# A change to a kernel

A Trainium2 kernel in Tile for eight cores. Each change is traced through the code before it is run; then its result is given, and at the end why.

## The inputs

From the reference program:

~~~python
D_MODEL = 1024
BATCH = 1
SEQ = 512
DEPTH = 1
HGRN_HEADS = 4
HGRN_HEAD_DIM = 128
HGRN_WIDTH = HGRN_HEADS * HGRN_HEAD_DIM
HGRN_CHUNK = 64
FOX_HEADS = 8
FOX_HEAD_DIM = 64
FOX_WIDTH = FOX_HEADS * FOX_HEAD_DIM
FOX_QBLOCK = 128
PEER_HEADS = 8
PEER_DK = 256
PEER_DK_HALF = PEER_DK // 2
N_KEYS = 128
N_EXPERTS = N_KEYS * N_KEYS
PEER_TOPK = 16
PEER_CHUNK = 128
RMS_EPS = 1e-6
_IN_SIZES = (HGRN_WIDTH, HGRN_WIDTH, HGRN_WIDTH, HGRN_WIDTH,
             FOX_WIDTH, FOX_WIDTH, FOX_WIDTH, FOX_HEADS,
             D_MODEL, D_MODEL)
IN_WIDTH = sum(_IN_SIZES)
IN_SPLITS = tuple(int(v) for v in np.cumsum(_IN_SIZES)[:-1])
kernel_name = "hgrn2_fox_gated_peer_block"
_drawn_inputs = setup_float32
def setup_float32(seed: int = 0) -> dict:
    key = jax.random.key(0)
    ks = jax.random.split(key, 16)
    f32 = jnp.float32
    nrm = lambda k, shape, s: jax.random.normal(k, shape, f32) * s
    return {
        "x": nrm(ks[0], (BATCH, SEQ, D_MODEL), 1.0),
        "norm_mix_w": 1.0 + nrm(ks[1], (DEPTH, D_MODEL), 0.02),
        "w_in": nrm(ks[2], (DEPTH, D_MODEL, IN_WIDTH), D_MODEL ** -0.5),
        "hgrn_lb_logits": nrm(ks[3], (DEPTH + 1, HGRN_WIDTH), 0.5),
        "hgrn_norm_w": 1.0 + nrm(ks[4], (DEPTH, HGRN_WIDTH), 0.02),
        "fox_f_bias": 2.0 + nrm(ks[5], (DEPTH, FOX_HEADS), 0.5),
        "w_branch_hgrn": nrm(ks[6], (DEPTH, HGRN_WIDTH, D_MODEL), HGRN_WIDTH ** -0.5),
        "w_branch_fox": nrm(ks[7], (DEPTH, FOX_WIDTH, D_MODEL), FOX_WIDTH ** -0.5),
        "w_out": nrm(ks[8], (DEPTH, D_MODEL, D_MODEL), D_MODEL ** -0.5),
        "norm_ffn_w": 1.0 + nrm(ks[9], (DEPTH, D_MODEL), 0.02),
        "peer_w_q": nrm(ks[10], (DEPTH, D_MODEL, PEER_HEADS * PEER_DK), D_MODEL ** -0.5),
        "peer_sub_keys": nrm(ks[11], (DEPTH, PEER_HEADS, 2, N_KEYS, PEER_DK_HALF), PEER_DK_HALF ** -0.5),
        "peer_u": nrm(ks[12], (DEPTH, N_EXPERTS, D_MODEL), D_MODEL ** -0.5),
        "peer_v": nrm(ks[13], (DEPTH, N_EXPERTS, D_MODEL), 0.5),
        "norm_final_w": 1.0 + nrm(ks[14], (D_MODEL,), 0.02),
    }
def setup_float32(seed=0):
    import zlib
    import numpy as np
    out = dict(_drawn_inputs(seed))
    spreads = {}
    factors = {'hgrn_norm_w': 3.012, 'norm_final_w': 2.874}
    for name, (base, spread) in spreads.items():
        noise = np.random.default_rng([zlib.crc32(name.encode()), seed]).standard_normal(out[name].shape)
        drawn = base * np.exp(spread * noise) if base else spread * noise
        out[name] = __import__('jax').numpy.asarray(drawn.astype(out[name].dtype))
    for name, factor in factors.items():
        out[name] = (out[name] * factor).astype(out[name].dtype)
    return out
def setup_inputs():
    return {k: jnp.asarray(v).astype(jnp.bfloat16) for k, v in setup_float32(0).items()}
~~~

## The kernel

This version passes the check below.

~~~python
import concourse.bass as bass
from concourse import mybir
from concourse.kernels.custom_comms.mesh import (
    tile_mesh_allgather_device,
    tile_mesh_alltoall_device,
    tile_mesh_einops_device,
    tile_mesh_reducescatter_device,
)
BF = mybir.dt.bfloat16
F32 = mybir.dt.float32
U32 = mybir.dt.uint32
A = mybir.AluOpType
AF = mybir.ActivationFunctionType
AX = mybir.AxisListType
RG = [list(range(8))]
ALL = ("core_a", "core_b", "hbm")
NQ = 4
def input_shard_spec():
    return {
        "hgrn_lb_logits": (None, ("core_a", "core_b")),
        "hgrn_norm_w": (None, ALL),
        "fox_f_bias": (None, ALL),
        "peer_w_q": (None, None, ALL),
        "peer_sub_keys": (None, ALL, None, None, None),
        "peer_u": (None, ALL, None),
        "peer_v": (None, ALL, None),
    }
def kernel(tc, ins, outs):
    nc = tc.nc
    V, S, G, PE, SP = nc.vector, nc.scalar, nc.gpsimd, nc.tensor, nc.sync
    pid = SP.partition_id()
    x = ins["x"]
    w_in = ins["w_in"]
    with (
        tc.sbuf_pool(name="keep", bufs=1) as keep,
        tc.psum_pool(name="ps", bufs=1) as ps,
    ):
        def bank(dt=F32, tag="mx"):
            n = 512 if dt == F32 else 1024
            return ps.tile([128, n], dt, tag=tag, name=tag, bufs={"mx": 4, "ut": 2, "v": 2}[tag])
        ident = keep.tile([128, 128], BF, name="ident")
        G.memset(ident[:], 1.0)
        G.affine_select(ident[:], ident[:], pattern=[[-1, 128]], compare_op=A.is_equal, fill=0.0, base=0, channel_multiplier=1)
        epst = keep.tile([128, 1], F32, name="epst")
        V.memset(epst[:], 1e-6)
        mhalf = keep.tile([128, 4], F32, name="mhalf")
        V.memset(mhalf[:], -0.5)
        peer_cm = tc.sbuf_pool(name="mixp", bufs=1)
        mp = peer_cm.__enter__()
        xt = [mp.tile([128, 1024], BF, name=f"x{i}", tag=f"x{i}") for i in range(4)]
        for i in range(4):
            (SP if i % 2 == 0 else S).dma_start(out=xt[i][:], in_=x[0, 128 * i:128 * i + 128, :])
        wnb = mp.tile([128, 1024], BF, name="wnb")
        S.dma_start(out=wnb[:], in_=ins["norm_mix_w"][0:1, :].partition_broadcast(128))
        wst = mp.tile([128, 8, 768], BF, name="wst")
        wv = mp.tile([128, 8, 192], BF, name="wv")
        wff = mp.tile([128, 8, 8], BF, name="wff")
        def wcols(off, n):
            return w_in[0, :, bass.ds(off, n)].rearrange("(k p) c -> p k c", p=128)
        head = (pid // 2) * 128
        par = (pid % 2) * 64
        SP.dma_start(out=wst[:, :, 0:128], in_=wcols(head + 512, 128))
        SP.dma_start(out=wst[:, :, 128:256], in_=wcols(head, 128))
        SP.dma_start(out=wst[:, :, 256:320], in_=wcols(pid * 64 + 2560, 64))
        SP.dma_start(out=wff[:, :, 0:1], in_=wcols(pid + 3584, 1))
        SP.dma_start(out=wst[:, :, 384:448], in_=wcols(pid * 64 + 2048, 64))
        SP.dma_start(out=wst[:, :, 448:512], in_=wcols(pid * 64 + 1536, 64))
        SP.dma_start(out=wv[:, :, 0:64], in_=wcols(head + 1088 - par, 64))
        SP.dma_start(out=wv[:, :, 64:128], in_=wcols(pid * 64 + 1024, 64))
        SP.dma_start(out=wv[:, :, 128:192], in_=wcols(pid * 64 + 3072, 64))
        SP.dma_start(out=wst[:, :, 512:640], in_=wcols(pid * 128 + 3592, 128))
        SP.dma_start(out=wst[:, :, 640:768], in_=wcols(pid * 128 + 4616, 128))
        lbt = mp.tile([128, 2], BF, name="lbt")
        G.dma_start(out=lbt[:], in_=ins["hgrn_lb_logits"].rearrange("a c -> c a"))
        nwt = mp.tile([128, 1], BF, name="nwt")
        G.dma_start(out=nwt[64:128, :], in_=ins["hgrn_norm_w"].rearrange("a c -> c a"))
        fbt = mp.tile([128, 1], BF, name="fbt")
        G.dma_start(out=fbt[64:65, :], in_=ins["fox_f_bias"][:, :])
        wab = mp.tile([128, 8, 1024], BF, name="wab")
        SP.dma_start(out=wab[0:64], in_=ins["w_branch_fox"][0].rearrange("(s p) n -> p s n", p=64))
        SP.dma_start(out=wab[64:128], in_=ins["w_branch_hgrn"][0].rearrange("(s p) n -> p s n", p=64))
        wout = mp.tile([128, 8, 1024], BF, name="wout")
        SP.dma_start(out=wout[:], in_=ins["w_out"][0].rearrange("(k p) n -> p k n", p=128))
        xown = mp.tile([64, 1024], BF, name="xown")
        SP.dma_start(out=xown[:], in_=x[0, bass.ds(pid * 64, 64), :])
        wfb = mp.tile([64, 1024], BF, name="wfb")
        SP.dma_start(out=wfb[:], in_=ins["norm_ffn_w"][0:1, :].partition_broadcast(64))
        wlb = keep.tile([64, 1024], BF, name="wlb")
        SP.dma_start(out=wlb[:], in_=ins["norm_final_w"][:].unsqueeze(0).partition_broadcast(64))
        wq = keep.tile([128, 8, 256], BF, name="wq")
        SP.dma_start(out=wq[:], in_=ins["peer_w_q"][0].rearrange("(k p) n -> p k n", p=128))
        keys = keep.tile([128, 2, 128], BF, name="keys")
        SP.dma_start(out=keys[:], in_=ins["peer_sub_keys"][0, 0].rearrange("a n d -> n a d"))
        ut = keep.tile([128, 8, 2048], BF, name="ut")
        us = []
        for e in range(16):
            u = keep.tile([128, 1024], BF, tag="us", name="us", bufs=8)
            SP.dma_start(out=u[:], in_=ins["peer_u"][0, 128 * e:128 * e + 128, :])
            us.append(u)
        hmask = mp.tile([128, 32], F32, name="hmask")
        G.memset(hmask[:], 1.0)
        for j in range(4):
            G.affine_select(hmask[32 * j:32 * j + 32, :], hmask[32 * j:32 * j + 32, :], pattern=[[1, 32]], compare_op=A.is_ge, fill=0.0, base=0, channel_multiplier=-1)
        fmask = mp.tile([128, 128], BF, name="fmask")
        G.memset(fmask[:], 0.0)
        G.affine_select(fmask[:], fmask[:], pattern=[[-1, 128]], compare_op=A.is_ge, fill=-1e30, base=0, channel_multiplier=1)
        ones = mp.tile([128, 512], BF, name="ones")
        G.memset(ones[:], 1.0)
        onef = mp.tile([128, 128], F32, name="onef")
        G.memset(onef[:], 1.0)
        vblk = mp.tile([128, 4, 4, 128], BF, name="vblk")
        G.memset(vblk[:], 0.0)
        stb = mp.tile([128, 4, 128], BF, name="stb")
        G.memset(stb[:], 0.0)
        xT = mp.tile([128, 8, 512], BF, name="xT")
        ssq = mp.tile([128, 4], F32, name="ssq")
        rst = mp.tile([128, 4], F32, name="rst")
        junk = mp.tile([128, 1024], BF, name="junk")
        for i in range(4):
            S.activation(junk[:], xt[i][:], AF.Square, accum_out=ssq[:, i:i + 1])
            V.tensor_scalar(rst[:, i:i + 1], ssq[:, i:i + 1], 1.0 / 1024, 1e-6, op0=A.mult, op1=A.add)
            G.tensor_tensor(rst[:, i:i + 1], rst[:, i:i + 1], mhalf[:, i:i + 1], op=A.pow)
            V.scalar_tensor_tensor(xt[i][:], xt[i][:], rst[:, i:i + 1], wnb[:], op0=A.mult, op1=A.mult)
            pt = bank(BF)
            for k in range(8):
                PE.transpose(pt[:, 128 * k:128 * k + 128], xt[i][:, 128 * k:128 * k + 128], ident[:])
            V.tensor_copy(xT[:, :, 128 * i:128 * i + 128], pt[:].rearrange("p (k t) -> p k t", k=8))
        def proj(lo, n):
            p = bank()
            for k in range(8):
                PE.matmul(p[0:n, :], lhsT=wst[:, k, lo:lo + n], rhs=xT[:, k, :], start=(k == 0), stop=(k == 7))
            return p
        lb = mp.tile([128, 4], F32, name="lb")
        V.tensor_tensor(lb[:, 0:1], lbt[:, 0:1], lbt[:, 1:2], op=A.subtract)
        S.activation(lb[:, 1:2], lb[:, 0:1], AF.Tanh, scale=0.5)
        V.tensor_scalar(lb[:, 2:3], lb[:, 1:2], 0.25, 0.75, op0=A.mult, op1=A.add)
        V.tensor_scalar(lb[:, 3:4], lb[:, 1:2], -0.25, 0.25, op0=A.mult, op1=A.add)
        lbA, lbB = lb[:, 2:3], lb[:, 3:4]
        nlbB = mp.tile([128, 1], F32, name="nlbB")
        V.tensor_scalar(nlbB[:], lbB, -1.0, None, op0=A.mult)
        thf = mp.tile([128, 512], F32, name="thf")
        pf = proj(0, 128)
        S.activation(thf[:], pf[:], AF.Tanh, scale=0.5)
        pq = proj(128, 128)
        sq = mp.tile([128, 512], BF, name="sq")
        S.activation(sq[:], pq[:], AF.Silu)
        kk = mp.tile([128, 512], BF, name="kk")
        V.tensor_scalar(kk[:], thf[:], nlbB[:], lbB, op0=A.mult, op1=A.add)
        pk = proj(256, 64)
        pff = bank()
        for k in range(8):
            PE.matmul(pff[64:65, :], lhsT=wff[:, k, 0:1], rhs=xT[:, k, :], start=(k == 0), stop=(k == 7))
        fk = mp.tile([64, 512], BF, name="fk")
        S.copy(fk[:], pk[0:64, :])
        zf = mp.tile([128, 4, 512], F32, name="zf")
        V.tensor_scalar(zf[64:65, 0, :], pff[64:65, :], fbt[64:65, :], None, op0=A.add)
        pqg = proj(384, 128)
        fq = mp.tile([64, 512], BF, name="fq")
        S.mul(fq[:], pqg[0:64, :], 0.125)
        sg = mp.tile([128, 512], BF, name="sg")
        S.activation(sg[64:128, :], pqg[64:128, :], AF.Silu)
        vh = mp.tile([128, 4, 128], BF, name="vh")
        vf = mp.tile([128, 4, 64], BF, name="vf")
        for i2 in range(2):
            pv = bank()
            for i in (2 * i2, 2 * i2 + 1):
                o = 192 * (i % 2)
                for k in range(8):
                    PE.matmul(pv[:, o:o + 192], lhsT=xT[:, k, 128 * i:128 * i + 128], rhs=wv[:, k, :], start=(k == 0), stop=(k == 7))
            pv3 = pv[:, 0:384].rearrange("p (i c) -> p i c", i=2)
            S.copy(vh[:, 2 * i2:2 * i2 + 2, :], pv3[:, :, 0:128])
            V.tensor_copy(vf[:, 2 * i2:2 * i2 + 2, :], pv3[:, :, 128:192])
        for j in range(4):
            G.tensor_copy(vblk[32 * j:32 * j + 32, :, j, :], vh[32 * j:32 * j + 32, :, :])
        gab = mp.tile([128, 8, 2, 64], BF, name="gab")
        for g in range(2):
            pg = proj(512 + 128 * g, 128)
            S.activation(gab[:, :, g, :], pg[:].rearrange("p (s t) -> p s t", s=8), AF.Tanh, scale=0.5)
        gr = mp.tile([128, 8, 2, 64], BF, name="gr")
        tile_mesh_alltoall_device(tc, gr[:].rearrange("p s g t -> p s (g t)"), gab[:].rearrange("p s g t -> p s (g t)"), replica_groups=RG)
        lf = mp.tile([128, 512], F32, name="lf", tag="x0")
        S.activation(lf[:], thf[:], AF.Ln, bias=lbA, scale=lbB)
        L = mp.tile([128, 16, 32], F32, name="L", tag="x1")
        V.tensor_tensor_scan(L[:].rearrange("p c t -> p (c t)"), ones[:], lf[:], 0.0, op0=A.mult, op1=A.add)
        Lr = mp.tile([128, 16, 32], F32, name="Lr", tag="x2")
        V.tensor_tensor(Lr[:], L[:], L[:, :, 15:16].to_broadcast([128, 16, 32]), op=A.subtract)
        Lr2 = Lr[:].rearrange("p c t -> p (c t)")
        eq = mp.tile([128, 512], BF, name="eq")
        S.activation(eq[:], Lr2, AF.Exp)
        ek = mp.tile([128, 512], BF, name="ek")
        S.activation(ek[:], Lr2, AF.Exp, scale=-1.0)
        qd = mp.tile([128, 512], BF, name="qd")
        V.tensor_tensor(qd[:], sq[:], eq[:], op=A.mult)
        kd = mp.tile([128, 512], BF, name="kd")
        V.tensor_tensor(kd[:], kk[:], ek[:], op=A.mult)
        Fc = mp.tile([128, 15], F32, name="Fc")
        V.tensor_tensor(Fc[:].unsqueeze(2), L[:, 1:16, 15:16], L[:, 0:15, 15:16], op=A.subtract)
        S.activation(Fc[:], Fc[:], AF.Exp)
        ptk = bank(BF)
        for i in range(4):
            PE.transpose(ptk[:, 128 * i:128 * i + 128], kd[:, 128 * i:128 * i + 128], ident[:])
        kdn = mp.tile([128, 512], BF, name="kdn")
        V.tensor_copy(kdn[:], ptk[:, 0:512])
        psc = bank()
        for i in range(4):
            PE.matmul(psc[:, 128 * i:128 * i + 128], lhsT=kd[:, 128 * i:128 * i + 128], rhs=qd[:, 128 * i:128 * i + 128], start=True, stop=True)
        psc3 = psc[:].rearrange("p (i t) -> p i t", i=4)
        for j in range(4):
            r = slice(32 * j, 32 * j + 32)
            V.tensor_tensor(stb[r, :, 32 * j:32 * j + 32], psc3[r, :, 32 * j:32 * j + 32], hmask[r, :].unsqueeze(1).to_broadcast([32, 4, 32]), op=A.mult)
        Q = [None] * 16
        R = [None] * 16
        for i in range(4):
            pkv = bank()
            PE.matmul(pkv[:], lhsT=kdn[:, 128 * i:128 * i + 128], rhs=vblk[:, i].rearrange("p j v -> p (j v)"), start=True, stop=True)
            for j in range(4):
                c = 4 * i + j
                if c == 15:
                    break
                Q[c] = mp.tile([128, 128], F32, tag="Q", name="Q", bufs=3)
                if c == 0:
                    V.tensor_copy(Q[c][:], pkv[:, 0:128])
                else:
                    V.scalar_tensor_tensor(Q[c][:], Q[c - 1][:], Fc[:, c - 1:c], pkv[:, 128 * j:128 * j + 128], op0=A.mult, op1=A.add)
                R[c + 1] = mp.tile([128, 128], BF, tag="R", name="R", bufs=15)
                S.mul(R[c + 1][:], Q[c][:], Fc[:, c:c + 1])
        po = bank()
        for i in range(4):
            PE.matmul(po[:, 128 * i:128 * i + 128], lhsT=vh[:, i, :], rhs=stb[:, i, :], start=True, stop=False)
            for j in range(4):
                c = 4 * i + j
                if c:
                    PE.matmul(po[:, 32 * c:32 * c + 32], lhsT=R[c][:], rhs=qd[:, 32 * c:32 * c + 32], start=False, stop=(j == 3))
        osq = mp.tile([128, 512], BF, name="osq")
        S.activation(osq[:], po[:], AF.Square)
        pss = bank()
        PE.matmul(pss[:], lhsT=ones[:, 0:128], rhs=osq[:], start=True, stop=True)
        orr = mp.tile([128, 512], F32, name="orr")
        S.activation(orr[64:128], pss[64:128, :], AF.Ln, bias=epst[64:128, :], scale=1.0 / 128)
        S.activation(orr[64:128], orr[64:128], AF.Exp, scale=-0.5)
        ab = mp.tile([128, 8, 64], BF, name="ab")
        ab2 = ab[:].rearrange("p s t -> p (s t)")
        ot = mp.tile([128, 512], F32, name="ot")
        V.tensor_tensor(ot[64:128], po[64:128, :], orr[64:128], op=A.mult)
        V.scalar_tensor_tensor(ab2[64:128], ot[64:128], nwt[64:128, :], sg[64:128, :], op0=A.mult, op1=A.mult)
        z = zf[64:65]
        V.tensor_scalar(z[:, 1, :], z[:, 0, :], -1.0, None, op0=A.mult)
        V.tensor_tensor(z[:, 1, :], z[:, 0, :], z[:, 1, :], op=A.max)
        S.activation(z[:, 1, :], z[:, 1, :], AF.Exp, scale=-1.0)
        S.activation(z[:, 1, :], z[:, 1, :], AF.Ln, bias=1.0)
        V.scalar_tensor_tensor(z[:, 2, :], z[:, 0, :], 0.0, z[:, 1, :], op0=A.min, op1=A.subtract)
        V.tensor_tensor_scan(z[:, 3, :], ones[64:65, :], z[:, 2, :], 0.0, op0=A.mult, op1=A.add)
        pcb = bank()
        PE.matmul(pcb[:], lhsT=onef[64:65, :], rhs=z[:, 3, :], start=True, stop=True)
        cb = mp.tile([128, 512], F32, name="cb", tag="x3")
        S.copy(cb[:], pcb[:])
        mxs = mp.tile([128, 12], F32, name="mxs")
        PT = mp.tile([128, 10, 128], BF, name="PT")
        first = [0, 4, 7, 9]
        for i in range(4):
            n = 128 * (i + 1)
            pS = bank()
            PE.matmul(pS[:, 0:n], lhsT=fq[:, 128 * i:n], rhs=fk[:, 0:n], start=True, stop=False)
            PE.matmul(pS[:, n - 128:n], lhsT=ident[:], rhs=fmask[:], start=False, stop=True)
            sc = mp.tile([128, 512], F32, tag="sc", name="sc", bufs=2)
            V.tensor_tensor(sc[:, 0:n], pS[:, 0:n], cb[:, 0:n], op=A.subtract)
            V.tensor_reduce(mxs[:, i:i + 1], sc[:, 0:n], axis=AX.X, op=A.max, negate=True)
            P = mp.tile([128, 512], BF, tag="P", name="P", bufs=2)
            S.activation(P[:, 0:n], sc[:, 0:n], AF.Exp, bias=mxs[:, i:i + 1], accum_out=mxs[:, 4 + i:5 + i])
            V.reciprocal(mxs[:, 8 + i:9 + i], mxs[:, 4 + i:5 + i])
            V.tensor_scalar(P[:, 0:n], P[:, 0:n], mxs[:, 8 + i:9 + i], None, op0=A.mult)
            ptp = bank(BF)
            for j in range(i + 1):
                PE.transpose(ptp[:, 128 * j:128 * j + 128], P[:, 128 * j:128 * j + 128], ident[:])
            for j in range(i + 1):
                V.tensor_copy(PT[:, first[j] + i - j, :], ptp[:, 128 * j:128 * j + 128])
        pob = bank()
        for j in range(4):
            PE.matmul(pob[0:64, 128 * j:512], lhsT=vf[:, j, :], rhs=PT[:, first[j]:first[j] + 4 - j, :].rearrange("p i t -> p (i t)"), start=(j == 0), stop=(j == 3))
        S.copy(ab2[0:64], pob[0:64, :])
        rab = mp.tile([128, 8, 64], BF, name="rab")
        tile_mesh_alltoall_device(tc, rab[:], ab[:], replica_groups=RG)
        pa, pb = bank(), bank()
        for k in range(8):
            for s in range(8):
                PE.matmul(pa[:, 64 * k:64 * k + 64], lhsT=wab[64:128, s, 128 * k:128 * k + 128], rhs=rab[64:128, s, :], start=(s == 0), stop=(s == 7))
            for s in range(8):
                PE.matmul(pb[:, 64 * k:64 * k + 64], lhsT=wab[0:64, s, 128 * k:128 * k + 128], rhs=rab[0:64, s, :], start=(s == 0), stop=(s == 7))
        m1 = mp.tile([128, 8, 64], BF, name="m1")
        m2 = mp.tile([128, 8, 64], BF, name="m2")
        for hh in range(2):
            ks = slice(4 * hh, 4 * hh + 4)
            cs = slice(256 * hh, 256 * hh + 256)
            V.scalar_tensor_tensor(m1[:, ks, :], gr[:, ks, 0, :], 1.0, pa[:, cs].rearrange("p (k t) -> p k t", k=4), op0=A.add, op1=A.mult)
            V.scalar_tensor_tensor(m2[:, ks, :], gr[:, ks, 1, :], 1.0, pb[:, cs].rearrange("p (k t) -> p k t", k=4), op0=A.add, op1=A.mult)
            V.tensor_tensor(m1[:, ks, :], m1[:, ks, :], m2[:, ks, :], op=A.add)
        h2 = keep.tile([64, 1024], F32, name="h2")
        ph = [bank(), bank()]
        for hh in range(2):
            for k in range(8):
                PE.matmul(ph[hh][0:64, :], lhsT=m1[:, k, :], rhs=wout[:, k, 512 * hh:512 * hh + 512], start=(k == 0), stop=(k == 7))
            V.scalar_tensor_tensor(h2[:, 512 * hh:512 * hh + 512], ph[hh][0:64, :], 0.5, xown[:, 512 * hh:512 * hh + 512], op0=A.mult, op1=A.add)
        st2 = keep.tile([64, 4], F32, name="st2")
        S.activation(junk[0:64, :], h2[:], AF.Square, accum_out=st2[:, 0:1])
        V.tensor_scalar(st2[:, 1:2], st2[:, 0:1], 1.0 / 1024, 1e-6, op0=A.mult, op1=A.add)
        G.tensor_tensor(st2[:, 1:2], st2[:, 1:2], mhalf[0:64, 0:1], op=A.pow)
        xn2 = mp.tile([64, 1024], BF, name="xn2")
        V.scalar_tensor_tensor(xn2[:], h2[:], st2[:, 1:2], wfb[:], op0=A.mult, op1=A.mult)
        pt2 = bank(BF)
        for k in range(8):
            PE.transpose(pt2[:, 64 * k:64 * k + 64], xn2[:, 128 * k:128 * k + 128], ident[0:64, 0:64])
        x2s = mp.tile([128, 512], BF, name="x2s")
        V.tensor_copy(x2s[:], pt2[:, 0:512])
        x2 = keep.tile([128, 8, 512], BF, name="x2")
        tile_mesh_allgather_device(tc, x2[:].rearrange("p k (r t) -> p k r t", r=8), x2s[:].rearrange("p (k t) -> p k t", k=8), "R p k t -> S p k R t", replica_groups=RG)
        ptq = [bank(BF, "ut"), bank(BF, "ut")]
        wqT = keep.tile([128, 2, 1024], BF, name="wqT")
        for p in range(2):
            for k in range(8):
                PE.transpose(ptq[p][:, 128 * k:128 * k + 128], wq[:, k, 128 * p:128 * p + 128], ident[:])
            S.copy(wqT[:, p, :], ptq[p][:])
        pkT = bank(BF, "ut")
        keyT = keep.tile([128, 2, 128], BF, name="keyT")
        for p in range(2):
            PE.transpose(pkT[:, 128 * p:128 * p + 128], keys[:, p, :], ident[:])
        V.tensor_copy(keyT[:].rearrange("p a n -> p (a n)"), pkT[:, 0:256])
        wsc = keep.tile([128, 8, 256], BF, name="wsc")
        for k2 in range(4):
            pw = bank(F32, "ut")
            for kk2 in range(2):
                k = 2 * k2 + kk2
                for p in range(2):
                    PE.matmul(pw[:, 256 * kk2 + 128 * p:256 * kk2 + 128 * p + 128], lhsT=wqT[:, p, 128 * k:128 * k + 128], rhs=keyT[:, p, :], start=True, stop=True)
            S.copy(wsc[:, 2 * k2:2 * k2 + 2, :].rearrange("p k n -> p (k n)"), pw[:])
        for e in range(16):
            pu = bank(BF, "ut")
            for k in range(8):
                PE.transpose(pu[:, 128 * k:128 * k + 128], us[e][:, 128 * k:128 * k + 128], ident[:])
            pu3 = pu[:].rearrange("p (k n) -> p k n", k=8)
            V.tensor_copy(ut[:, 0:4, 128 * e:128 * e + 128], pu3[:, 0:4, :])
            S.copy(ut[:, 4:8, 128 * e:128 * e + 128], pu3[:, 4:8, :])
        peer_cm.__exit__(None, None, None)
        with tc.sbuf_pool(name="peer", bufs=1, reuse_waits="tile") as pp:
            iot = pp.tile([128, 128, 16], BF, name="iot")
            G.iota(iot[:], pattern=[[1, 128], [0, 16]], base=0, channel_multiplier=0, allow_small_or_imprecise_dtypes=True)
            iob = pp.tile([128, 16], F32, name="iob")
            G.iota(iob[:], pattern=[[1, 16]], base=0, channel_multiplier=0, allow_small_or_imprecise_dtypes=True)
            vt = pp.tile([128, 16, 1024], BF, name="vt")
            for e4 in range(4):
                SP.dma_start(out=vt[:, 4 * e4:4 * e4 + 4, :], in_=ins["peer_v"][0, 512 * e4:512 * e4 + 512, :].rearrange("(a p) d -> p a d", p=128))
            cidx = [None] * NQ
            def topk(q):
                pss2 = bank(F32, "ut")
                for k in range(8):
                    PE.matmul(pss2[:, 0:256], lhsT=x2[:, k, q::4], rhs=wsc[:, k, :], start=(k == 0), stop=(k == 7))
                s0 = pp.tile([128, 2, 128], F32, tag="s0", name="s0", bufs=2)
                S.copy(s0[:].rearrange("p a n -> p (a n)"), pss2[:, 0:256])
                s1 = pp.tile([128, 2, 128], F32, tag="s1", name="s1", bufs=1)
                vv = pp.tile([128, 2, 16], F32, tag="vv", name="vv", bufs=2)
                ix = pp.tile([128, 2, 16], U32, tag="ix", name="ix", bufs=2)
                for p in range(2):
                    V.max(vv[:, p, 0:8], s0[:, p, :])
                    V.max_index(ix[:, p, 0:8], vv[:, p, 0:8], s0[:, p, :])
                    V.match_replace(s1[:, p, :], vv[:, p, 0:8], s0[:, p, :], -3e38)
                    V.max(vv[:, p, 8:16], s1[:, p, :])
                    V.max_index(ix[:, p, 8:16], vv[:, p, 8:16], s1[:, p, :])
                ixf = pp.tile([128, 2, 16], BF, tag="ixf", name="ixf", bufs=2)
                V.tensor_copy(ixf[:], ix[:])
                ca = pp.tile([128, 16, 16], F32, tag="ca", name="ca", bufs=1)
                V.tensor_tensor(ca[:], vv[:, 0, :].unsqueeze(2).to_broadcast([128, 16, 16]), vv[:, 1:2, :].to_broadcast([128, 16, 16]), op=A.add)
                ca2 = ca[:].rearrange("p a b -> p (a b)")
                cb2 = pp.tile([128, 256], F32, tag="cb2", name="cb2", bufs=1)
                tv = pp.tile([128, 16], F32, tag="tv", name="tv", bufs=2)
                ti = pp.tile([128, 16], U32, tag="ti", name="ti", bufs=2)
                V.max(tv[:, 0:8], ca2)
                V.max_index(ti[:, 0:8], tv[:, 0:8], ca2)
                V.match_replace(cb2[:], tv[:, 0:8], ca2, -3e38)
                V.max(tv[:, 8:16], cb2[:])
                V.max_index(ti[:, 8:16], tv[:, 8:16], cb2[:])
                jk = pp.tile([128, 2, 16], U32, tag="jk", name="jk", bufs=2)
                V.tensor_scalar(jk[:, 0, :], ti[:], 4, None, op0=A.logical_shift_right)
                V.tensor_scalar(jk[:, 1, :], ti[:], 15, None, op0=A.bitwise_and)
                eqt = pp.tile([128, 2, 16, 16], BF, tag="eqt", name="eqt", bufs=1)
                V.tensor_tensor(eqt[:], jk[:].unsqueeze(3).to_broadcast([128, 2, 16, 16]), iob[:].unsqueeze(1).unsqueeze(1).to_broadcast([128, 2, 16, 16]), op=A.is_equal)
                V.tensor_tensor(eqt[:], eqt[:], ixf[:].unsqueeze(2).to_broadcast([128, 2, 16, 16]), op=A.mult)
                co = pp.tile([128, 3, 16], BF, tag="co", name="co", bufs=2)
                with nc.allow_low_precision(reason="exact small integers, one nonzero term each"):
                    V.tensor_reduce(co[:, 0:2, :], eqt[:], axis=AX.X, op=A.add)
                gt = pp.tile([128, 3, 16], F32, tag="gt", name="gt", bufs=2)
                gs = pp.tile([128, 2], F32, tag="gs", name="gs", bufs=2)
                V.tensor_scalar(gt[:, 0, :], tv[:], tv[:, 0:1], None, op0=A.subtract)
                S.activation(gt[:, 0, :], gt[:, 0, :], AF.Tanh, scale=0.5)
                V.tensor_scalar(gt[:, 1, :], gt[:, 0, :], -1.0, 1.0, op0=A.mult, op1=A.add)
                V.reciprocal(gt[:, 1, :], gt[:, 1, :])
                V.scalar_tensor_tensor(gt[:, 2, :], gt[:, 0, :], 1.0, gt[:, 1, :], op0=A.add, op1=A.mult)
                V.tensor_reduce(gs[:, 0:1], gt[:, 2, :], axis=AX.X, op=A.add)
                V.reciprocal(gs[:, 1:2], gs[:, 0:1])
                V.tensor_scalar(co[:, 2, :], gt[:, 2, :], gs[:, 1:2], None, op0=A.mult)
                rc = pp.tile([16, 8, 48], BF, tag="rc", name="rc", bufs=2)
                tile_mesh_einops_device(tc, rc[:], co[:].rearrange("p a b -> p (a b)"), rearrange="R (S i) c -> S i R c", replica_groups=RG, stream="idx")
                cidx[q] = rc
            grt = [None] * NQ
            def gates(q):
                rc = cidx[q]
                rt = pp.tile([16, 3, 128], BF, tag="rt", name="rt", bufs=2)
                V.tensor_copy(rt[:].rearrange("p v (r k) -> p r v k", r=8), rc[:].rearrange("p r (v k) -> p r v k", v=3))
                pti = bank(BF, "ut")
                for v in range(3):
                    PE.transpose(pti[:, 16 * v:16 * v + 16], rt[:, v, :], ident[0:16, 0:16])
                it = pp.tile([128, 3, 16], BF, tag="it", name="it", bufs=2)
                V.tensor_copy(it[:].rearrange("p v i -> p (v i)"), pti[:, 0:48])
                oq = pp.tile([128, 128, 16], BF, tag="oq", name="oq", bufs=2)
                op_ = pp.tile([128, 128, 16], BF, tag="op", name="op", bufs=2)
                V.tensor_tensor(oq[:], iot[:], it[:, 1:2, :].to_broadcast([128, 128, 16]), op=A.is_equal)
                V.tensor_tensor(op_[:], iot[:], it[:, 0:1, :].to_broadcast([128, 128, 16]), op=A.is_equal)
                V.tensor_tensor(op_[:], op_[:], it[:, 2:3, :].to_broadcast([128, 128, 16]), op=A.mult)
                gsd = pp.tile([128, 8, 16, 16], BF, tag="gsd", name="gsd", bufs=2)
                for t4 in range(4):
                    pg = bank(F32, "ut")
                    for t in range(4):
                        i = 4 * t4 + t
                        PE.matmul(pg[:, 128 * t:128 * t + 128], lhsT=oq[:, :, i], rhs=op_[:, :, i], start=True, stop=True)
                    S.copy(gsd[:, :, :, 4 * t4:4 * t4 + 4].rearrange("p s a t -> p (s a) t"), pg[:].rearrange("p (t e) -> p e t", t=4))
                gq = pp.tile([128, 8, 256], BF, tag="gq", name="gq", bufs=NQ)
                tile_mesh_alltoall_device(tc, gq[:], gsd[:].rearrange("p s a t -> p s (a t)"), replica_groups=RG, stream="g")
                grt[q] = gq
            at = pp.tile([128, 16, 4, 128], BF, name="at", tag="at")
            def upart(es):
                for e in es:
                    pu = bank()
                    for k in range(8):
                        PE.matmul(pu[:], lhsT=ut[:, k, 128 * e:128 * e + 128], rhs=x2[:, k, :], start=(k == 0), stop=(k == 7))
                    S.activation(at[:, e].rearrange("p q m -> p m q"), pu[:].rearrange("p (m q) -> p m q", q=4), AF.Gelu)
            yr = pp.tile([64, 1024], BF, name="yr")
            def vpart(q):
                wt = pp.tile([128, 16, 8, 16], BF, tag="wt", name="wt", bufs=2)
                V.tensor_tensor(wt[:], at[:, :, q, :].rearrange("p a (r t) -> p a r t", r=8), grt[q][:].rearrange("p r (a t) -> p a r t", a=16), op=A.mult)
                ys = pp.tile([128, 1024], BF, tag="ys", name="ys", bufs=2)
                for hh in range(2):
                    py = bank(F32, "v")
                    for e in range(16):
                        PE.matmul(py[:], lhsT=wt[:, e].rearrange("p r t -> p (r t)"), rhs=vt[:, e, 512 * hh:512 * hh + 512], start=(e == 0), stop=(e == 15))
                    (S.copy if hh == 0 else V.tensor_copy)(ys[:, 512 * hh:512 * hh + 512], py[:])
                tile_mesh_reducescatter_device(tc, yr[q::4, :], ys[:], "R (S t) n -> S t n", replica_groups=RG)
            for q in range(NQ):
                topk(q)
                upart(range(4 * q, 4 * q + 4))
                if q:
                    gates(q - 1)
            gates(NQ - 1)
            for q in range(NQ):
                vpart(q)
            V.tensor_tensor(h2[:], h2[:], yr[:], op=A.add)
            jk2 = pp.tile([64, 1024], BF, name="jk2")
            S.activation(jk2[:], h2[:], AF.Square, accum_out=st2[:, 2:3])
            V.tensor_scalar(st2[:, 3:4], st2[:, 2:3], 1.0 / 1024, 1e-6, op0=A.mult, op1=A.add)
            G.tensor_tensor(st2[:, 3:4], st2[:, 3:4], mhalf[0:64, 0:1], op=A.pow)
            yo = pp.tile([64, 1024], BF, name="yo")
            V.scalar_tensor_tensor(yo[:], h2[:], st2[:, 3:4], wlb[:], op0=A.mult, op1=A.mult)
            ya = pp.tile([64, 8, 1024], BF, name="ya", tag="at")
            tile_mesh_allgather_device(tc, ya[:], yo[:], "R p f -> S p R f", replica_groups=RG)
            SP.dma_start(out=outs[0][0].rearrange("(r p) d -> p r d", r=8), in_=ya[:])
~~~

## The check

Each version is built for the chip and then run in the instruction-level simulator with its race detector on. The run must end, and the outputs must be finite and agree with the reference within bounds. A version can fail by a data race, a semaphore race, a deadlock, NaN or inf, wrong values, a read of memory that it has not written, or a refusal by the build. The simulator fills memory that was never written with NaN and refuses most reads of bytes that still belong to an earlier tile. Tile gives a tile its slot at its first write; tiles of one tag take their slots in the order in which the code first writes them, while other ready work may be reordered; a deadlock over slots is found when the kernel is built.

## Change 1, to the kernel above

~~~diff
--- before.py
+++ after.py
@@ -30,6 +30,8 @@
     V, S, G, PE, SP = nc.vector, nc.scalar, nc.gpsimd, nc.tensor, nc.sync
     pid = SP.partition_id()
     x = ins["x"]
+    def after_dep(inst, before):
+        tc.add_manual_dep(inst.ins, before.ins.name, mybir.DependencyInfo(mybir.DependencyClass.Sync, mybir.DependencyReason.DATA))
     w_in = ins["w_in"]
     with (
         tc.sbuf_pool(name="keep", bufs=1) as keep,
@@ -43,6 +45,10 @@
         G.affine_select(ident[:], ident[:], pattern=[[-1, 128]], compare_op=A.is_equal, fill=0.0, base=0, channel_multiplier=1)
         epst = keep.tile([128, 1], F32, name="epst")
         V.memset(epst[:], 1e-6)
+        blk = keep.tile([128, 128], F32, name="blk")
+        G.memset(blk[:], 1.0)
+        G.affine_select(blk[:].rearrange("p (g j) -> p g j", j=8), blk[:].rearrange("p (g j) -> p g j", j=8), pattern=[[-8, 16], [0, 8]], compare_op=A.is_ge, fill=0.0, base=0, channel_multiplier=1)
+        G.affine_select(blk[:].rearrange("p (g j) -> p g j", j=8), blk[:].rearrange("p (g j) -> p g j", j=8), pattern=[[8, 16], [0, 8]], compare_op=A.is_ge, fill=0.0, base=7, channel_multiplier=-1)
         mhalf = keep.tile([128, 4], F32, name="mhalf")
         V.memset(mhalf[:], -0.5)
         peer_cm = tc.sbuf_pool(name="mixp", bufs=1)
@@ -82,11 +88,13 @@
         wout = mp.tile([128, 8, 1024], BF, name="wout")
         SP.dma_start(out=wout[:], in_=ins["w_out"][0].rearrange("(k p) n -> p k n", p=128))
         xown = mp.tile([64, 1024], BF, name="xown")
-        SP.dma_start(out=xown[:], in_=x[0, bass.ds(pid * 64, 64), :])
+        for q in range(NQ):
+            SP.dma_start(out=xown[q::4, :], in_=x[0, bass.ds(pid * 64 + 16 * q, 16), :])
         wfb = mp.tile([64, 1024], BF, name="wfb")
         SP.dma_start(out=wfb[:], in_=ins["norm_ffn_w"][0:1, :].partition_broadcast(64))
-        wlb = keep.tile([64, 1024], BF, name="wlb")
-        SP.dma_start(out=wlb[:], in_=ins["norm_final_w"][:].unsqueeze(0).partition_broadcast(64))
+        wlb = keep.tile([128, 128], BF, name="wlb")
+        for t in range(16):
+            S.dma_start(out=wlb[8 * t:8 * t + 8, :], in_=ins["norm_final_w"].rearrange("(b n) -> b n", b=8))
         wq = keep.tile([128, 8, 256], BF, name="wq")
         SP.dma_start(out=wq[:], in_=ins["peer_w_q"][0].rearrange("(k p) n -> p k n", p=128))
         keys = keep.tile([128, 2, 128], BF, name="keys")
@@ -158,7 +166,7 @@
         fq = mp.tile([64, 512], BF, name="fq")
         S.mul(fq[:], pqg[0:64, :], 0.125)
         sg = mp.tile([128, 512], BF, name="sg")
-        S.activation(sg[64:128, :], pqg[64:128, :], AF.Silu)
+        S.activation(sg[64:128, :].rearrange("p (s t q) -> p s q t", s=8, q=4), pqg[64:128, :].rearrange("p (s q t) -> p s q t", s=8, q=4), AF.Silu)
         vh = mp.tile([128, 4, 128], BF, name="vh")
         vf = mp.tile([128, 4, 64], BF, name="vf")
         for i2 in range(2):
@@ -175,7 +183,7 @@
         gab = mp.tile([128, 8, 2, 64], BF, name="gab")
         for g in range(2):
             pg = proj(512 + 128 * g, 128)
-            S.activation(gab[:, :, g, :], pg[:].rearrange("p (s t) -> p s t", s=8), AF.Tanh, scale=0.5)
+            S.activation(gab[:, :, g, :].rearrange("p s (t q) -> p s q t", q=4), pg[:].rearrange("p (s q t) -> p s q t", s=8, q=4), AF.Tanh, scale=0.5)
         gr = mp.tile([128, 8, 2, 64], BF, name="gr")
         tile_mesh_alltoall_device(tc, gr[:].rearrange("p s g t -> p s (g t)"), gab[:].rearrange("p s g t -> p s (g t)"), replica_groups=RG)
         lf = mp.tile([128, 512], F32, name="lf", tag="x0")
@@ -239,10 +247,12 @@
         S.activation(orr[64:128], pss[64:128, :], AF.Ln, bias=epst[64:128, :], scale=1.0 / 128)
         S.activation(orr[64:128], orr[64:128], AF.Exp, scale=-0.5)
         ab = mp.tile([128, 8, 64], BF, name="ab")
-        ab2 = ab[:].rearrange("p s t -> p (s t)")
+        ab4 = ab[:].rearrange("p s (t q) -> p s q t", q=4)
+        def perm(ap):
+            return ap.rearrange("p (s q t) -> p s q t", s=8, q=4)
         ot = mp.tile([128, 512], F32, name="ot")
-        V.tensor_tensor(ot[64:128], po[64:128, :], orr[64:128], op=A.mult)
-        V.scalar_tensor_tensor(ab2[64:128], ot[64:128], nwt[64:128, :], sg[64:128, :], op0=A.mult, op1=A.mult)
+        V.tensor_tensor(ot[64:128].rearrange("p (s t q) -> p s q t", s=8, q=4), perm(po[64:128, :]), perm(orr[64:128]), op=A.mult)
+        V.scalar_tensor_tensor(ab[64:128].rearrange("p s t -> p (s t)"), ot[64:128], nwt[64:128, :], sg[64:128, :], op0=A.mult, op1=A.mult)
         z = zf[64:65]
         V.tensor_scalar(z[:, 1, :], z[:, 0, :], -1.0, None, op0=A.mult)
         V.tensor_tensor(z[:, 1, :], z[:, 0, :], z[:, 1, :], op=A.max)
@@ -250,7 +260,7 @@
         S.activation(z[:, 1, :], z[:, 1, :], AF.Ln, bias=1.0)
         V.scalar_tensor_tensor(z[:, 2, :], z[:, 0, :], 0.0, z[:, 1, :], op0=A.min, op1=A.subtract)
         V.tensor_tensor_scan(z[:, 3, :], ones[64:65, :], z[:, 2, :], 0.0, op0=A.mult, op1=A.add)
-        pcb = bank()
+        pcb = bank(F32, "v")
         PE.matmul(pcb[:], lhsT=onef[64:65, :], rhs=z[:, 3, :], start=True, stop=True)
         cb = mp.tile([128, 512], F32, name="cb", tag="x3")
         S.copy(cb[:], pcb[:])
@@ -259,7 +269,7 @@
         first = [0, 4, 7, 9]
         for i in range(4):
             n = 128 * (i + 1)
-            pS = bank()
+            pS = bank(F32, "v")
             PE.matmul(pS[:, 0:n], lhsT=fq[:, 128 * i:n], rhs=fk[:, 0:n], start=True, stop=False)
             PE.matmul(pS[:, n - 128:n], lhsT=ident[:], rhs=fmask[:], start=False, stop=True)
             sc = mp.tile([128, 512], F32, tag="sc", name="sc", bufs=2)
@@ -269,15 +279,15 @@
             S.activation(P[:, 0:n], sc[:, 0:n], AF.Exp, bias=mxs[:, i:i + 1], accum_out=mxs[:, 4 + i:5 + i])
             V.reciprocal(mxs[:, 8 + i:9 + i], mxs[:, 4 + i:5 + i])
             V.tensor_scalar(P[:, 0:n], P[:, 0:n], mxs[:, 8 + i:9 + i], None, op0=A.mult)
-            ptp = bank(BF)
+            ptp = bank(BF, "v")
             for j in range(i + 1):
                 PE.transpose(ptp[:, 128 * j:128 * j + 128], P[:, 128 * j:128 * j + 128], ident[:])
             for j in range(i + 1):
                 V.tensor_copy(PT[:, first[j] + i - j, :], ptp[:, 128 * j:128 * j + 128])
-        pob = bank()
+        pob = bank(F32, "v")
         for j in range(4):
             PE.matmul(pob[0:64, 128 * j:512], lhsT=vf[:, j, :], rhs=PT[:, first[j]:first[j] + 4 - j, :].rearrange("p i t -> p (i t)"), start=(j == 0), stop=(j == 3))
-        S.copy(ab2[0:64], pob[0:64, :])
+        S.copy(ab4[0:64], perm(pob[0:64, :]))
         rab = mp.tile([128, 8, 64], BF, name="rab")
         tile_mesh_alltoall_device(tc, rab[:], ab[:], replica_groups=RG)
         pa, pb = bank(), bank()
@@ -304,6 +314,8 @@
         S.activation(junk[0:64, :], h2[:], AF.Square, accum_out=st2[:, 0:1])
         V.tensor_scalar(st2[:, 1:2], st2[:, 0:1], 1.0 / 1024, 1e-6, op0=A.mult, op1=A.add)
         G.tensor_tensor(st2[:, 1:2], st2[:, 1:2], mhalf[0:64, 0:1], op=A.pow)
+        h2d = nc.dram_tensor("h2d", [NQ, 16, 1024], F32)
+        h2c = [keep.tile([128, 128], F32, name=f"h2c{q}") for q in range(NQ)]
         xn2 = mp.tile([64, 1024], BF, name="xn2")
         V.scalar_tensor_tensor(xn2[:], h2[:], st2[:, 1:2], wfb[:], op0=A.mult, op1=A.mult)
         pt2 = bank(BF)
@@ -345,16 +357,26 @@
             G.iota(iot[:], pattern=[[1, 128], [0, 16]], base=0, channel_multiplier=0, allow_small_or_imprecise_dtypes=True)
             iob = pp.tile([128, 16], F32, name="iob")
             G.iota(iob[:], pattern=[[1, 16]], base=0, channel_multiplier=0, allow_small_or_imprecise_dtypes=True)
+            s0a = pp.tile([128, NQ, 256], F32, name="s0a")
+            for q2 in range(2):
+                pss2 = bank()
+                for q in (2 * q2, 2 * q2 + 1):
+                    for k in range(8):
+                        mm = PE.matmul(pss2[:, 256 * (q % 2):256 * (q % 2) + 256], lhsT=x2[:, k, q::4], rhs=wsc[:, k, :], start=(k == 0), stop=(k == 7))
+                        first_mm = mm if q + k == 0 else first_mm
+                S.copy(s0a[:, 2 * q2:2 * q2 + 2, :].rearrange("p a n -> p (a n)"), pss2[:])
             vt = pp.tile([128, 16, 1024], BF, name="vt")
             for e4 in range(4):
-                SP.dma_start(out=vt[:, 4 * e4:4 * e4 + 4, :], in_=ins["peer_v"][0, 512 * e4:512 * e4 + 512, :].rearrange("(a p) d -> p a d", p=128))
+                d = SP.dma_start(out=vt[:, 4 * e4:4 * e4 + 4, :], in_=ins["peer_v"][0, 512 * e4:512 * e4 + 512, :].rearrange("(a p) d -> p a d", p=128))
+                after_dep(d, first_mm)
+            for q in range(NQ):
+                d = SP.dma_start(out=h2d[q], in_=h2[q::4, :])
+                after_dep(d, first_mm)
+            for q in range(NQ):
+                S.dma_start(out=h2c[q][:], in_=h2d[q].rearrange("t (b n) -> (t b) n", b=8))
             cidx = [None] * NQ
             def topk(q):
-                pss2 = bank(F32, "ut")
-                for k in range(8):
-                    PE.matmul(pss2[:, 0:256], lhsT=x2[:, k, q::4], rhs=wsc[:, k, :], start=(k == 0), stop=(k == 7))
-                s0 = pp.tile([128, 2, 128], F32, tag="s0", name="s0", bufs=2)
-                S.copy(s0[:].rearrange("p a n -> p (a n)"), pss2[:, 0:256])
+                s0 = s0a[:, q].rearrange("p (a n) -> p a n", a=2)
                 s1 = pp.tile([128, 2, 128], F32, tag="s1", name="s1", bufs=1)
                 vv = pp.tile([128, 2, 16], F32, tag="vv", name="vv", bufs=2)
                 ix = pp.tile([128, 2, 16], U32, tag="ix", name="ix", bufs=2)
@@ -431,32 +453,55 @@
                     for k in range(8):
                         PE.matmul(pu[:], lhsT=ut[:, k, 128 * e:128 * e + 128], rhs=x2[:, k, :], start=(k == 0), stop=(k == 7))
                     S.activation(at[:, e].rearrange("p q m -> p m q"), pu[:].rearrange("p (m q) -> p m q", q=4), AF.Gelu)
-            yr = pp.tile([64, 1024], BF, name="yr")
-            def vpart(q):
+            def weigh(q):
                 wt = pp.tile([128, 16, 8, 16], BF, tag="wt", name="wt", bufs=2)
                 V.tensor_tensor(wt[:], at[:, :, q, :].rearrange("p a (r t) -> p a r t", r=8), grt[q][:].rearrange("p r (a t) -> p a r t", a=16), op=A.mult)
+                return wt
+            def vpart(q, wt):
                 ys = pp.tile([128, 1024], BF, tag="ys", name="ys", bufs=2)
                 for hh in range(2):
                     py = bank(F32, "v")
                     for e in range(16):
                         PE.matmul(py[:], lhsT=wt[:, e].rearrange("p r t -> p (r t)"), rhs=vt[:, e, 512 * hh:512 * hh + 512], start=(e == 0), stop=(e == 15))
                     (S.copy if hh == 0 else V.tensor_copy)(ys[:, 512 * hh:512 * hh + 512], py[:])
-                tile_mesh_reducescatter_device(tc, yr[q::4, :], ys[:], "R (S t) n -> S t n", replica_groups=RG)
-            for q in range(NQ):
-                topk(q)
-                upart(range(4 * q, 4 * q + 4))
-                if q:
-                    gates(q - 1)
-            gates(NQ - 1)
-            for q in range(NQ):
-                vpart(q)
-            V.tensor_tensor(h2[:], h2[:], yr[:], op=A.add)
-            jk2 = pp.tile([64, 1024], BF, name="jk2")
-            S.activation(jk2[:], h2[:], AF.Square, accum_out=st2[:, 2:3])
-            V.tensor_scalar(st2[:, 3:4], st2[:, 2:3], 1.0 / 1024, 1e-6, op0=A.mult, op1=A.add)
-            G.tensor_tensor(st2[:, 3:4], st2[:, 3:4], mhalf[0:64, 0:1], op=A.pow)
-            yo = pp.tile([64, 1024], BF, name="yo")
-            V.scalar_tensor_tensor(yo[:], h2[:], st2[:, 3:4], wlb[:], op0=A.mult, op1=A.mult)
-            ya = pp.tile([64, 8, 1024], BF, name="ya", tag="at")
-            tile_mesh_allgather_device(tc, ya[:], yo[:], "R p f -> S p R f", replica_groups=RG)
-            SP.dma_start(out=outs[0][0].rearrange("(r p) d -> p r d", r=8), in_=ya[:])
+                yr = pp.tile([128, 128], BF, tag="yr", name="yr", bufs=2)
+                tile_mesh_reducescatter_device(tc, yr[:], ys[:], "R (S t) (b n) -> S (t b) n", {"b": 8}, replica_groups=RG)
+                return yr
+            def finish(q, yr):
+                V.tensor_tensor(h2c[q][:], h2c[q][:], yr[:], op=A.add)
+                jk2 = pp.tile([128, 128], BF, tag="jk2", name="jk2", bufs=2)
+                st3 = pp.tile([128, 3], F32, tag="st3", name="st3", bufs=2)
+                S.activation(jk2[:], h2c[q][:], AF.Square, accum_out=st3[:, 0:1])
+                prs = bank()
+                PE.matmul(prs[:, 0:1], lhsT=blk[:], rhs=st3[:, 0:1], start=True, stop=True)
+                V.tensor_scalar(st3[:, 1:2], prs[:, 0:1], 1.0 / 1024, 1e-6, op0=A.mult, op1=A.add)
+                G.tensor_tensor(st3[:, 2:3], st3[:, 1:2], mhalf[:, 0:1], op=A.pow)
+                yo = pp.tile([128, 128], BF, tag="yo", name="yo", bufs=2)
+                V.scalar_tensor_tensor(yo[:], h2c[q][:], st3[:, 2:3], wlb[:], op0=A.mult, op1=A.mult)
+                ya = pp.tile([128, 8, 128], BF, tag="ya", name="ya", bufs=2)
+                tile_mesh_allgather_device(tc, ya[:], yo[:], "R p f -> S p R f", replica_groups=RG, stream="ag")
+                SP.dma_start(out=outs[0][0].rearrange("(r q t) (b n) -> q (t b) r n", r=8, q=4, b=8)[q], in_=ya[:])
+            ys = [None] * NQ
+            topk(0)
+            upart(range(0, 5))
+            topk(1)
+            gates(0)
+            upart(range(5, 10))
+            topk(2)
+            gates(1)
+            upart(range(10, 16))
+            w0 = weigh(0)
+            topk(3)
+            y0 = vpart(0, w0)
+            gates(2)
+            w1 = weigh(1)
+            y1 = vpart(1, w1)
+            gates(3)
+            w2 = weigh(2)
+            y2 = vpart(2, w2)
+            finish(0, y0)
+            w3 = weigh(3)
+            finish(1, y1)
+            y3 = vpart(3, w3)
+            finish(2, y2)
+            finish(3, y3)
~~~

### Trace

1. The diff, hunk by hunk.
 - `after_dep` wraps `tc.add_manual_dep`.
 - `blk`, a 128x128 F32 block mask, is added to `keep`.
 - `xown` is loaded by four DMAs into `xown[q::4]`. `wlb` becomes [128,128], loaded by 16 DMAs.
 - `sg`, `gab`, `ot` and `ab` get a permuted token order.
 - `pcb`, `pS`, `ptp`, `pob` move to PSUM tag "v".
 - `h2d` (DRAM) and four `h2c` tiles appear.
 - `s0a` replaces the per-q `s0`, in "mx" banks. The `vt` and `h2d` DMAs get manual edges.
 - `vpart` splits into `weigh`, `vpart` and `finish`. `yr`, `yo`, `ya` change shape, and the loop becomes a written-out sequence.

2. Does `blk` hold the right groups? The first select keeps p - 8g >= 0, the second 8g - p + 7 >= 0. For g=0, p is 0..7; for g=9, 72..79; for g=15, 120..127. `PE.matmul(prs[:, 0:1], lhsT=blk[:], rhs=st3[:, 0:1]` therefore gives each partition the sum over its eight partitions. Both operands are F32, and the output is one column of an "mx" bank with `start=True`. V reads that column; the pow on G touches only SBUF.

3. Is the token order the same everywhere? `xown[q::4]` takes rows `pid * 64 + 16 * q` onward, so slot 4t+q holds token 16q+t: q=0 fills 0,4,..,60 and q=3 fills 3,7,..,63, all 64 rows. `gab[..."p s (t q) -> p s q t"]` reads input column 16q+t into 4t+q. `sg` and `ot` do the same within each s block of 64, so their contiguous product into `ab` matches. `ab4` does it for the fox half. Attention and recurrence run before this, in natural order. All agree.

4. Are the permuted operands legal? `ot`, `po`, `orr` have three free dims, 8x4x16, and start at partition 64. Only `orr` is an SBUF tensor input there. The next operation has `ot`, `sg` and `nwt`, all starting at 64, so there is no mixed start quadrant. The passing `eqt` product also has three free dims.

5. Can tag "v" lock with two slots? Write order is pcb, pS0, ptp0, pS1, ptp1, ..., pS3, ptp3, pob. pcb ends at the copy to `cb`. pS0 ends at its subtraction. ptp0 needs P0, made from `sc`, so it holds nothing pS0 needs. pS1 can follow into the freed bank. Each wait points to an earlier tile's reader. A [128,1024] BF tile and a [128,512] F32 tile are both 2048 bytes, one bank.

6. Scores: `pss2` for q2=0 holds q=0 at columns 0..255 and q=1 at 256..511. The second group's first matmul clears the bank's bits, but the Trainium skill's PSUM page says bits are cleared, not data, and the first group is already complete. One copy fills `s0a[:, 0:2]`; q2=1 fills 2:4. `topk(q)` reads 256 values as two halves of 128, all written. `first_mm` is bound at q=0, k=0 before its first reuse.

7. Manual edges: the `vt` and `h2d` DMAs are tied to `first_mm`, which needs `x2` and `wsc`. Neither comes from `vt`, `h2d` or `h2c`, so an edge in either direction closes no cycle.

8. Who orders `h2d`? SP writes `h2d[q]` from `h2[q::4, :]`; ACT's queue reads it into `h2c[q]`. The skill's DMA page says two DMAs are not ordered without a completion wait. No manual edge is printed for this pair. Both accesses name the same tensor `h2d` inside the context, where dependencies are recorded from accesses. Whether a plain DRAM tensor is included is not printed. The four slices are disjoint and written once, so only read-after-write matters. This stays open, a possible race and not a shown one.

9. Does the shape agree at `finish`? `h2d[q]` is 16 rows x 1024; "(t b) n" with b=8 gives partition 8t+b. The scatter writes "(t b) n" with the same b. `wlb[8t+b]` holds weights 128b.., matching. The output view merges t stride 1024 with b stride 128 (8 x 128 = 1024), and row 64r+16q+t is the natural token. The helper's handling of `{"b": 8}`, which joins a partition index with a column block, is in unseen lines.

10. Does `yr`, bufs=2, deadlock? y0 and y1 take both slots. y2's first write comes before `finish(0, y0)` in code and waits for yr0's release. That release needs `V.tensor_tensor(h2c[0], ..., yr[:])`, which needs only y0 and `h2c[0]`, neither from y2. It is ready work and may move ahead. y3 needs yr1, released by `finish(1)`, which precedes it. No cycle, provided the unseen collective code does not pin later vector work.

11. Other tags: `wt` has two slots; w2 waits for vpart(0), printed earlier, and w3 for vpart(1). `rc`: topk(2) follows gates(0), topk(3) follows gates(1). `gq` has four slots. `upart` covers 0..4, 5..9, 10..15 before `weigh(0)`, so all of `at` is written. `ya` no longer borrows the "at" slot.

12. Space in bytes per partition. `keep`: 77860, from 77092 before (blk +512, h2c +2048, wlb -1792). `mixp`: 132512, unchanged. Together 210372, under about 208 KiB by about 2620; rounding of small tiles costs a few hundred. The `peer` pool: 125416 with `s0a` 4096, `ya` 4096 and small yr, yo, jk2; with `keep`, 203276, about 9.7 KB free. Both fit on printed lines.

13. Finding. Layout, banks, slots and space close. The riskiest new access is the ACT read of `h2d` after SP's write; it rests on recorded accesses to one named tensor. Second is the reduce-scatter with its split column, whose code is unseen. The third-slot wait on `yr` is closed by the independence of `finish(0)`. No fault certain on every schedule appears, so the forecast is a pass, with a race as the first alternative.

Verdict before the run: it passes the check (chance of passing: 66 in 100).

### Result

The version passed the check.

## Why change 1 passed

A near version read memory that it had not written, or went out of bounds:

~~~text
concourse.bass_interp.WorkerFailure: Worker process crashed during simulation: 1 (exit code 1), 2 (exit code 1), 3 (exit code 1), 4 (exit code 1), 5 (exit code 1), 6 (exit code 1), 7 (exit code 1), 8 (exit code 1)
Worker 1 raised ValueError: h2c0_814: access pattern [[1024, 16], [1, 1024]] at element offset 0, with 4-byte elements, spans bytes [0, 4096) of each partition, counted from the tensor's first byte there, but the tensor's bytes there are [0, 512). On trn2 a run past the end does not wrap into the next partition: it lands on whatever is allocated after the tensor in the same one. Keep the access inside the tensor, or allocate one tensor that covers the whole range
[cut]
~~~

From that version to this one:

~~~diff
--- before.py
+++ after.py
@@ -315,4 +315,5 @@
         V.tensor_scalar(st2[:, 1:2], st2[:, 0:1], 1.0 / 1024, 1e-6, op0=A.mult, op1=A.add)
         G.tensor_tensor(st2[:, 1:2], st2[:, 1:2], mhalf[0:64, 0:1], op=A.pow)
+        h2d = nc.dram_tensor("h2d", [NQ, 16, 1024], F32)
         h2c = [keep.tile([128, 128], F32, name=f"h2c{q}") for q in range(NQ)]
         xn2 = mp.tile([64, 1024], BF, name="xn2")
@@ -370,6 +371,8 @@
                 after_dep(d, first_mm)
             for q in range(NQ):
-                d = S.dma_start(out=h2c[q][:].rearrange("(t b) n -> t b n", b=8), in_=h2[q::4, :].rearrange("t (b n) -> t b n", b=8))
+                d = SP.dma_start(out=h2d[q], in_=h2[q::4, :])
                 after_dep(d, first_mm)
+            for q in range(NQ):
+                S.dma_start(out=h2c[q][:], in_=h2d[q].rearrange("t (b n) -> (t b) n", b=8))
             cidx = [None] * NQ
             def topk(q):
~~~

The riskiest spot is the move of `h2[q::4, :]`, 16 partitions of 1024 F32 values, into `h2c[q]`, 128 partitions of 128. The split of each row into eight pieces, which become partitions of their own, must not make a later dim on the SBUF side step whole partitions; here it is done where partitions do not count. This version writes `h2d[q]` from `h2[q::4, :]`, then runs `S.dma_start(out=h2c[q][:], in_=h2d[q].rearrange("t (b n) -> (t b) n", b=8))`. The rearrange is on DRAM; the SBUF destination is the plain tile, one row of 128 elements per partition.

The near version wrote `out=h2c[q][:].rearrange("(t b) n -> t b n", b=8)`, a split on the SBUF side, in which b steps whole partitions in a later dim. Its message names `h2c0` with pattern [[1024, 16], [1, 1024]]: 1024 elements run on in one partition, bytes [0, 4096), where the tile has [0, 512). The message says that a run past the end does not wrap into the next partition. The Trainium skill's page "DMA: Bandwidth & Descriptors" gives the rule behind it: an SBUF-side pattern takes its partition from dim 0 only, so the blocking is to be done with separate DMAs or on the DRAM side.

SP writes `h2d` and ACT's queue reads it. No manual edge joins the two; the order has to come from Tile's tracking of accesses to `h2d`. The detector reported no race there. The rest holds likewise: token slot 4t+q is used in `xown`, `gab`, `sg` and `ab`, and `finish` writes rows 64r+16q+t.

On a chip. No chip run of this version is shown, and a pass in the simulator leaves that open.

The trace in hindsight. Step 9 decided it for layout: `h2d[q]` as "(t b) n" gives partition 8t+b, as `yr` and `wlb` do. It did not say that splitting on the SBUF side would fail, the danger the near run shows.

Step 12 is false in one sum: "132512" for `mixp`; the printed tiles add to 132520, so the total is 210380, not "210372", and the margin less than "2620". The fit stands.

The result settles, for the simulator, step 8's open doubt about the `h2d` read after write, step 9's about the `{"b": 8}` helper argument and step 10's about the third `yr` slot. Steps 8, 9 and 10 rested on unseen tracking or helper code.

To carry over. When a DMA reshapes rows into more partitions, check that the SBUF operand steps partitions in dim 0 only (a split on the DRAM operand or separate DMAs do that), then, where a DRAM buffer is used, check what orders its write and read.
